# A change to a kernel

A Trainium2 kernel in raw Bass. Each change is traced through the code before it is run; then its result is given, and at the end why.

## The inputs

From the reference program:

~~~python
D_MODEL = 1024
BATCH = 1
SEQ = 512
DEPTH = 1
DEC_BATCH = 8
DEC_SEQ = 16
PAST_LEN = 256
CHUNK = 64
Q_BLOCK = 128
MLSTM_WIDTH = D_MODEL // 2
DIFF_WIDTH = D_MODEL - MLSTM_WIDTH
MLSTM_V_DIM = 128
MLSTM_QK_DIM = MLSTM_V_DIM // 2
N_MLSTM_HEADS = MLSTM_WIDTH // MLSTM_V_DIM
DIFF_V_DIM = 128
DIFF_QK_DIM = DIFF_V_DIM // 2
N_DIFF_HEADS = DIFF_WIDTH // DIFF_V_DIM
ROPE_DIM = DIFF_QK_DIM // 4
ROPE_THETA = 500000.0
D_FF = 2816
N_ADA = 9
NORM_EPS = 1e-6
PROJ_SIZES = (N_MLSTM_HEADS * MLSTM_QK_DIM, N_MLSTM_HEADS * MLSTM_QK_DIM, N_MLSTM_HEADS * MLSTM_V_DIM,
              MLSTM_WIDTH, N_MLSTM_HEADS, N_MLSTM_HEADS,
              N_DIFF_HEADS * 2 * DIFF_QK_DIM, N_DIFF_HEADS * 2 * DIFF_QK_DIM, N_DIFF_HEADS * DIFF_V_DIM)
kernel_name = 'hybrid_mlstm_diffattn_streaming_step'
_drawn_inputs = setup_inputs
def setup_inputs(seed: int = 0) -> dict:
    key = jax.random.key(seed)
    ks = jax.random.split(key, 24)
    f32 = jnp.float32
    def nrm(k, shape, s):
        return jax.random.normal(k, shape, f32) * s
    return {
        'x_prompt': nrm(ks[0], (BATCH, SEQ, D_MODEL), 1.0),
        'x_sample': nrm(ks[1], (DEC_BATCH, DEC_SEQ, D_MODEL), 1.0),
        'cache_k': nrm(ks[2], (DEPTH, DEC_BATCH, PAST_LEN, N_DIFF_HEADS, 2 * DIFF_QK_DIM), 1.0),
        'cache_v': nrm(ks[3], (DEPTH, DEC_BATCH, PAST_LEN, N_DIFF_HEADS, DIFF_V_DIM), 1.0),
        'state_C': nrm(ks[4], (DEPTH, DEC_BATCH, N_MLSTM_HEADS, MLSTM_V_DIM, MLSTM_QK_DIM), 0.3),
        'state_n': nrm(ks[5], (DEPTH, DEC_BATCH, N_MLSTM_HEADS, MLSTM_QK_DIM), 1.0),
        'state_m': nrm(ks[6], (DEPTH, DEC_BATCH, N_MLSTM_HEADS), 0.5),
        'c_prompt': nrm(ks[7], (BATCH, D_MODEL), 1.0),
        'c_sample': nrm(ks[8], (DEC_BATCH, D_MODEL), 1.0),
        'w_ada': nrm(ks[9], (DEPTH, D_MODEL, N_ADA * D_MODEL), D_MODEL ** -0.5),
        'b_ada': nrm(ks[10], (DEPTH, N_ADA * D_MODEL), 0.01),
        'g_norm': 1.0 + nrm(ks[11], (DEPTH, 6, D_MODEL), 0.05),
        'w_ffn1_in': nrm(ks[12], (DEPTH, D_MODEL, 2 * D_FF), D_MODEL ** -0.5),
        'w_ffn1_out': nrm(ks[13], (DEPTH, D_FF, D_MODEL), D_FF ** -0.5),
        'w_in': nrm(ks[14], (DEPTH, D_MODEL, PROJ_WIDTH), D_MODEL ** -0.5),
        'b_igate': nrm(ks[15], (DEPTH, N_MLSTM_HEADS), 0.1),
        'b_fgate': jnp.linspace(3.0, 6.0, N_MLSTM_HEADS, dtype=f32)[None, :] + nrm(ks[16], (DEPTH, N_MLSTM_HEADS), 0.1),
        'g_mlstm': 1.0 + nrm(ks[17], (DEPTH, N_MLSTM_HEADS, MLSTM_V_DIM), 0.05),
        'g_diff': 1.0 + nrm(ks[18], (DEPTH, N_DIFF_HEADS, DIFF_V_DIM), 0.05),
        'lambda_qk': nrm(ks[19], (DEPTH, 4, DIFF_QK_DIM), 0.1),
        'w_out': nrm(ks[20], (DEPTH, D_MODEL, D_MODEL), D_MODEL ** -0.5),
        'w_ffn2_in': nrm(ks[21], (DEPTH, D_MODEL, 2 * D_FF), D_MODEL ** -0.5),
        'w_ffn2_out': nrm(ks[22], (DEPTH, D_FF, D_MODEL), D_FF ** -0.5),
    }
def setup_inputs(seed=0):
    import zlib
    import numpy as np
    out = dict(_drawn_inputs(seed))
    spreads = {}
    factors = {'b_igate': 8.0, 'g_mlstm': 4.234, 'g_diff': 2.87}
    for name, (base, spread) in spreads.items():
        noise = np.random.default_rng([zlib.crc32(name.encode()), seed]).standard_normal(out[name].shape)
        drawn = base * np.exp(spread * noise) if base else spread * noise
        out[name] = __import__('jax').numpy.asarray(drawn.astype(out[name].dtype))
    for name, factor in factors.items():
        out[name] = (out[name] * factor).astype(out[name].dtype)
    return out
~~~

## The kernel

This version passes the check below. Parts that the changes do not touch are left out, as marked.

~~~python
from contextlib import ExitStack
import concourse.bass as bass
from concourse import mybir
P = 128
D = 1024
KT = D // P
SEQ, DB, DS, PAST = 512, 8, 16, 256
TOK = SEQ + DB * DS
NT = TOK // P
NTP = SEQ // P
HALF = TOK // 2
DFF = 2816
FT = DFF // P
NADA = 9
NB = 1 + DB
HM = HD = 4
DQ, DV = 64, 128
# ... lines 18 to 21 left out
UNIT = 2048
ADA_COLS = UNIT // KT
ADA_UNITS = NADA * D // ADA_COLS
ADA_FIRST = 2 * D // ADA_COLS // 2
ADA_OUT = ADA_UNITS - 2 * ADA_FIRST - FT
# ... lines 27 to 35 left out
CI, CMP, CMS, CBM = _col(P), _col(P), _col(P), _col(DB)
CSEL, CS18, CROPE = _col(P), _col(NB), _col(NT * 24)
CHEAD, CPAIR, CONE, CDELTA, CSIGN = _col(HM * P), _col(2 * P), _col(P), _col(HM * DB), _col(2)
CW = _c
# ... lines 40 to 75 left out
def from_zero(eng, turns, body):
    body(0)
    with eng.Fori(1, turns) as t:
        body(t)
# ... lines 80 to 84 left out
KB = 1024
def build(nc, i, o):
    with ExitStack() as ctx:
        base = (nc.sbuf_base + 31) // 32 * 32
        def at(name, off, shape, dt=F32):
            return nc.alloc_sbuf_tensor_at(name, shape, dt, offset=base + off)
        def sem(name):
            return ctx.enter_context(nc.semaphore(name))
        X = at("resid", 0, [P, NT, D])
# ... lines 94 to 100 stand in the diff
        CON = at("const", FIX, [P, CW])
        off = FIX + CW * 4
# ... lines 103 to 111 left out
        MODT = fixed("mod_t", [P, NADA * KT, NB])
        BT = fixed("b_ada_t", [P, NADA * KT])
# ... lines 114 to 116 left out
        CT = fixed("c_t", [P, KT, 32])
        SCA = fixed("scale_t", [P, KT, NB])
# ... lines 119 to 121 left out
        AROW = fixed("mod_rows", [P, 2, ADA_COLS])
# ... lines 123 to 132 left out
        XN = at("x_norm", 138 * KB, [P, NT, D])
# ... lines 134 to 154 left out
        DQT = at("dq_t", M0, [P, HD, TOK]); M0 += 10 * KB
        DKT = at("dk_t", M0, [P, HD, TOK]); M0 += 10 * KB
# ... lines 157 to 205 left out
        PS = ctx.enter_context(nc.psum_tensor("ps", [P, 8, 512], F32))
        ident = CON[:, CI:CI + P]
        small_landed = sem("small_landed")
        x_landed = sem("x_landed")
# ... lines 210 to 220 stand in the diff
        f_mm = [sem(f"f_mm{s}") for s in range(2)]
        f_silu = sem("f_silu")
        f_act = sem("f_act")
# ... lines 224 to 240 left out
        x_norm = sem("x_norm")
        x_tr = sem("x_tr")
        sca_ready = sem("sca_ready")
        v_p = sem("v_p")
        v_s = sem("v_s")
        h_hi = sem("h_hi")
        h_lo = sem("h_lo")
# ... lines 248 to 250 left out
        g_half = sem("g_half")
        g_free = sem("g_free")
        k_sent = [sem(f"k_sent{s}") for s in range(2)]
        g_bank = sem("g_bank")
# ... lines 255 to 338 left out
        w_ada = i["w_ada"].rearrange("l (k p) n -> p (l k) n", p=P)
# ... lines 340 to 344 left out
        x_s = i["x_sample"].rearrange("b s d -> (b s) d")
        k_cache = i["cache_k"].rearrange("l b (k p) h d -> p (l b) k (h d)", p=P)
# ... lines 347 to 354 stand in the diff
            return T[:, s, 0:4 * n].rearrange("p (k n) -> p k n", k=4)
        block = ctx.enter_context(nc.Block())
        @block.sync
        def _(sp):
            sp.dma_start(CON[:, :], i["const"]).then_inc(small_landed, 16)
            sp.dma_start(CALL[0:1, :], i["c_prompt"]).then_inc(small_landed, 16)
            sp.dma_start(CALL[1:NB, :], i["c_sample"]).then_inc(small_landed, 16)
            sp.dma_start(BG[0:NADA * KT, 0, :], i["b_ada"].rearrange("l (r p) -> (l r) p", p=P)).then_inc(small_landed, 16)
# ... lines 363 to 381 stand in the diff
                        for s in range(2):
                            n = (2 * f + half) * OUT_TURNS + t
                            sp.wait_ge(k_hi[s], 2 * n)
# ... lines 385 to 401 stand in the diff
            ffn_out_loads(0)
            def mixer_loads():
                sp.wait_ge(g_bank, 7 * NT)
# ... lines 405 to 409 left out
                sp.dma_start(NNAT[:, :, :].rearrange("b h d -> b (h d)"), i["state_n"].rearrange("l b h d -> (l b) (h d)")).then_inc(mst_landed, 16)
# ... lines 411 to 423 stand in the diff
            for g, (name, c0, n) in enumerate(GROUPS):
# ... lines 425 to 427 left out
                for s in range(2):
                    sp.wait_ge(g_hi[s], g)
                    sp.wait_ge(g_lo[s], g)
                    v = grp_view(RAW, s, n)
# ... lines 432 to 465 left out
            for s in range(2):
                sp.wait_ge(f_hi[s], 2 * FT)
                sp.wait_ge(f_lo[s], 2 * FT)
            ffn_out_loads(1)
            for t in range(NT):
                sp.wait_ge(x_new, 2 * NT + t + 1)
                dst = o["y_prompt"].rearrange("b (t p) d -> (b t) p d", p=P)[t] if t < NTP else o["y_sample"].rearrange("b s d -> (b s) d")
                sp.dma_start(dst, X[:, t, :]).then_inc(y_out, 16)
            sp.wait_ge(y_out, 16 * NT)
        @block.scalar
        def _(act):
# ... lines 477 to 480 left out
            act.activation(CT[:, :, 0:NB], PS[:, 7, 0:KT * NB].rearrange("p (k b) -> p k b", k=KT), ACT.Copy).then_inc(c_silu, 1)
            def norm_rows(p):
                for t in range(NT):
# ... lines 484 to 487 left out
                    act.activation(XN[:, t, :], X[:, t, :], ACT.Square, accum_out=SS[:, 0, t:t + 1]).then_inc(x_sq, 1)
# ... lines 489 to 491 left out
                for t in range(NT - 2, NT):
# ... lines 493 to 512 stand in the diff
                    act.activation(V[:, k % 4, 0:SEQ], PS[:, 4 + k % 2, :], ACT.Identity, bias=shift[:, k, :],
# ... lines 514 to 526 stand in the diff
                act.activation(SIL[:, :].rearrange("p (a n) -> p a n", a=2), PS[:, 0:2, 0:HALF], ACT.Silu).then_inc(f_silu, 1)
            def out_hi(s, t, n):
                act.wait_ge(k_landed[s], 16 * (n + 1))
                act.wait_ge(k_mm[s], n)
                act.activation(WH[:, 0, s * 1024:s * 1024 + 512], RAW[:, 0, s * 1024:s * 1024 + 512], ACT.Copy).then_inc(k_hi[s], 1)
                act.activation(ASTH[:, s, :], ACTT[:, bass.ds(2 * t + s, 1), :].rearrange("p a n -> p (a n)"), ACT.Copy).then_inc(k_hi[s], 1)
            def roots_table():
                act.activation(WARM[:, :], CON[:, CONE:CONE + 1], ACT.Sqrt)
            def gate_evac(r, js):
                for j in js:
                    act.wait_ge(gate_mm, 4 * r + j + 1)
                    act.activation(GATE_BUF[r][2][:, j // 2, 512 * (j % 2):512 * (j % 2) + 512], PS[:, 5 + j % 3, :], ACT.Copy).then_inc(gate_rows, 1)
# ... lines 539 to 545 left out
            def ffn_out(f):
                n0 = 2 * f * OUT_TURNS
                def turn(t, ada=False):
                    out_hi(0, t, n0 + t)
                    if isinstance(t, int) and t == 0:
# ... lines 551 to 557 stand in the diff
                gate_evac(2 * f, range(3))
                turn(ADA_OUT + 2)
                gate_evac(2 * f, [3])
                with act.Fori(ADA_OUT + 3, OUT_TURNS) as t:
                    turn(t)
# ... lines 563 to 566 left out
                with act.Fori(1, OUT_TURNS) as t:
# ... lines 568 to 570 left out
                y_squares(2 * f, 1, out_bank(f, 1))
# ... lines 572 to 587 stand in the diff
            def grp_hi(g, s):
                n = 4 * GROUPS[g][2]
                act.wait_ge(g_landed[s], 16 * (g + 2))
                act.activation(WH[:, s, 0:n], RAW[:, s, 0:n], ACT.Copy).then_inc(g_hi[s], 1)
            for s in range(2):
                act.wait_ge(k_mm[s], 2 * OUT_TURNS)
            norm(1, lambda k: grp_hi(0, k) if k < 2 else None)
            def evac(g, t, out, cols, func=ACT.Copy, scale=1.0):
                act.wait_ge(g_bank, NT * g + t + 1)
                act.activation(out, cols, func, scale=scale).then_inc(g_free, 1)
# ... lines 598 to 602 left out
            def gate_columns():
# ... lines 604 to 608 left out
                act.activation(COLA[:, :, :], PS[:, 7, 0:NT * HM].rearrange("p (t h) -> p t h", t=NT), ACT.Copy).then_inc(cols_exp, 1)
                act.activation(COLE[:, :, :, :].rearrange("p a t h -> p (a t h)"), PS[:, 7, NT * HM:4 * NT * HM], ACT.Exp).then_inc(cols_exp, 1)
            for g in range(7):
                if g < 6:
                    n = 4 * GROUPS[g + 1][2]
                    act.wait_ge(g_landed[0], 16 * (g + 3))
                    act.wait_ge(g_half, g + 1)
                    act.activation(WH[:, 0, 0:n], RAW[:, 0, 0:n], ACT.Copy).then_inc(g_hi[0], 1)
# ... lines 617 to 639 left out
                if g < 6:
                    act.wait_ge(g_landed[1], 16 * (g + 3))
                    act.wait_ge(g_bank, NT * (g + 1))
                    act.activation(WH[:, 1, 0:n], RAW[:, 1, 0:n], ACT.Copy).then_inc(g_hi[1], 1)
                if g == 1:
                    log_forget()
            for c in range(NT):
                act.wait_ge(m_arg, c + 1)
                act.activation(ARG[c % 2][:, :, :], ARG[c % 2][:, :, :], ACT.Exp).then_inc(m_exp, 1)
                for pr in {3: (0,), 4: (1, 2, 3)}.get(c, ()):
                    act.wait_ge(st_tr, pr + 1)
                    act.activation(SCT[:, pr, :, 0:DV], PS[:, 7, :].rearrange("p (h v) -> p h v", h=HM), ACT.Copy).then_inc(st_t, 1)
# ... lines 652 to 696 left out
            def keys_t(b):
# ... lines 698 to 700 left out
                act.activation(KCT[b % 2][:, :, 0:P], PS[:, 6 * (b % 2), :].rearrange("p (h t) -> p h t", h=HD), ACT.Copy).then_inc(s_kta, 1)
            def probs_t(b):
# ... lines 703 to 705 left out
                act.activation(PTS[:, 0:2, :], PS[:, 4, 0:2 * P].rearrange("p (k n) -> p k n", k=2), ACT.Copy).then_inc(s_pt, 1)
                act.activation(PTS[0:DS, 2, :], PS[0:DS, 4, 2 * P:3 * P], ACT.Copy).then_inc(s_pt, 1)
            def out_copy(b):
# ... lines 709 to 711 left out
                for h in range(HD):
                    cols = slice(h * DV, (h + 1) * DV)
# ... lines 714 to 738 left out
            for k in range(KT):
# ... lines 740 to 746 left out
                if k % 4 == 0:
                    act.activation(HTH[:, k:k + 4, SEQ:TOK], PS[:, 7, :].rearrange("p (j t) -> p j t", j=4), ACT.Copy)
                act.activation(HTH[:, k, 0:SEQ], PS[:, 5 + k % 2, :], ACT.Copy).then_inc(hh_hi, 1)
            act.wait_ge(g_half, 8)
            grp_hi(8, 0)
            gate_evac(1, range(4))
            y_squares(1, 0, lambda t: (g_bank, NT * 7 + t + 1))
            grp_hi(8, 1)
            roots_table()
# ... lines 756 to 766 stand in the diff
            residual(2)
        @block.tensor
        def _(pe):
            def mm(out, lhsT, rhs, start=True, stop=True):
                return pe.matmul(out, lhsT, rhs, start=start, stop=stop)
            pe.wait_ge(small_landed, 16 * 5)
            pe.wait_ge(c_silu, 1)
            for k in range(KT):
                q = pe.transpose(PS[:, 7, k * NB:(k + 1) * NB], CSI[:, k * P:(k + 1) * P], ident[0:NB, 0:NB])
            q.then_inc(c_tr, 1)
            pe.transpose(PS[:, 6, 0:NADA * KT], BG[0:NADA * KT, 0, :], ident[0:NADA * KT, 0:NADA * KT])
# ... lines 778 to 805 stand in the diff
                    if k < KT:
                        if k >= 2:
                            pe.wait_ge(v_p, KT * p + k - 1)
                            pe.wait_ge(v_s, KT * p + k - 1)
                        for t in range(NT):
                            dst = PS[:, 4 + k % 2, t * P:(t + 1) * P] if t < NTP else PS[:, 6 + k % 2, 0:P]
# ... lines 812 to 835 stand in the diff
                pe.wait_ge(f_lo[s], n + 1)
                pe.wait_ge(f_act if s else f_silu, n)
                for k in range(KT):
                    q = ffn_block(s, k)
                q.then_inc(f_mm[s], 1)
# ... lines 841 to 853 left out
            def ffn_out(f):
                for half in range(2):
                    n0 = (2 * f + half) * OUT_TURNS
                    def free(t):
# ... lines 858 to 861 left out
                        elif t == 2:
# ... lines 863 to 871 stand in the diff
                                out_mm(s, n).then_inc(k_mm[s], 1)
                    if half == 0:
                        if f == 0:
# ... lines 875 to 888 stand in the diff
                        turns(ADA_OUT + 2, OUT_TURNS - 1)
# ... lines 890 to 895 left out
            def gate_mms(r, js):
                pe.wait_ge(gate_bc, 2 * (r + 1))
                for j in js:
                    if j == 3:
                        pe.wait_ge(gate_rows, 4 * r + 1)
# ... lines 901 to 919 stand in the diff
                    pe.wait_ge(g_lo[half], 1)
                wh, wl = grp_view(WH, half, n), grp_view(WL, half, n)
                for t in range(NTP):
                    th, tl = (T[:, k, t * P:(t + 1) * P] for T in (HTH, HTL))
                    mm(PS[:, t, 0:n], th, wh[:, k % 4, :], k == 0, False)
                    mm(PS[:, t, 0:n], th, wl[:, k % 4, :], False, False)
                    q = mm(PS[:, t, 0:n], tl, wh[:, k % 4, :], False, k == KT - 1)
                    if k == KT - 1:
                        q.then_inc(g_bank, 1)
            norm(1, project_block)
            def project(g, s, t):
# ... lines 931 to 936 left out
                wh, wl = grp_view(WH, s, n), grp_view(WL, s, n)
# ... lines 938 to 952 left out
            def gate_transposes():
                pe.wait_ge(g_free, NT)
                for c in range(2):
                    for t in range(NT):
                        dst = PS[0:HM, 5 + c, t * P:(t + 1) * P] if t < NTP else PS[0:HM, 7, c * P:(c + 1) * P]
# ... lines 958 to 975 left out
            def segment_weights():
# ... lines 977 to 982 left out
                pe.transpose(PS[0:DB, 7, 40:44], WSR[:, 40:48], ident[0:HM, 0:HM]).then_inc(seg_mm, 1)
# ... lines 984 to 1168 left out
            def s_out(b):
# ... lines 1170 to 1175 left out
                mm(PS[:, 5, :], PTS[0:DS, 2, :], VN[b % 3][:, :], False, True).then_inc(s_o, 1)
# ... lines 1177 to 1186 left out
            def output_block(k):
# ... lines 1188 to 1191 left out
                wh, wl = grp_view(WH, half, n), grp_view(WL, half, n)
                for t in range(NT):
# ... lines 1194 to 1197 left out
                    if k == KT - 1:
                        q.then_inc(g_bank, 1)
                        if t == 0:
                            gate_mms(1, [3])
                if k == 3:
                    q.then_inc(g_half, 1)
# ... lines 1204 to 1225 left out
            for s in range(2):
                for t in range(NT):
# ... lines 1228 to 1230 left out
                    if s == 1:
                        q.then_inc(g_bank, 1)
                if s == 0:
# ... lines 1234 to 1241 stand in the diff
            ffn_out(1)
        @block.vector
        def _(dve):
            link = chain(dve, dvec)
            dve.memset(CT[:, :, NB:32], 0.0).then_inc(c_ready, 1)
            dve.wait_ge(c_tr, 2)
            dve.tensor_copy(BT[:, :], PS[:, 6, 0:NADA * KT]).then_inc(c_ready, 1)
            dve.tensor_copy(GT[:, :], PS[:, 6, P:P + 6 * KT]).then_inc(c_ready, 1)
            dve.wait_ge(c_ready, 3)
            def split_lo(dst, raw, hi):
                return dve.tensor_tensor(dst, raw, hi.bitcast(F32), ALU.subtract)
            def inverse_mean(col, squares, count, done):
                dve.wait_ge(squares, count)
                if col:
                    link(dve.tensor_tensor(SS[:, 1, :], SS[:, 1, :], SS[:, 2, :], ALU.add))
                link(dve.tensor_scalar(SS[:, col, :], SS[:, col, :], 1.0 / D, EPS, ALU.mult, ALU.add))
                dve.reciprocal(SS[:, col, :], SS[:, col, :]).then_inc(done, 1)
            def norm_rows(p):
                inverse_mean(0, x_sq, NT * (p + 1), x_ms)
                dve.wait_ge(x_rstd, p + 1)
# ... lines 1262 to 1290 stand in the diff
                        dve.wait_ge(h_lo, KT * p + k - 3)
                    link(dve.tensor_tensor(v, tr, sc, ALU.mult))
# ... lines 1293 to 1305 stand in the diff
                dve.tensor_tensor(ACTT[:, bass.ds(m, 1), :].rearrange("p m (a n) -> p (m a) n", a=2), SIL[:, :].rearrange("p (a n) -> p a n", a=2),
                                  PS[:, 2:4, 0:HALF], ALU.mult).then_inc(f_act, 1)
            def out_lo(s, t, n):
                dve.wait_ge(k_hi[s], 2 * n + 1)
                w = slice(s * 1024, s * 1024 + 512)
                split_lo(WL[:, 0, w], RAW[:, 0, w], WH[:, 0, w]).then_inc(k_lo[s], 1)
                dve.wait_ge(k_hi[s], 2 * n + 2)
                split_lo(ASTL[:, s, :], ACTT[:, bass.ds(2 * t + s, 1), :].rearrange("p a n -> p (a n)"), ASTH[:, s, :]).then_inc(k_lo[s], 1)
            def y_gated(r, half):
                for t in range(NT):
# ... lines 1316 to 1318 left out
                    cols = slice(half * 512, (half + 1) * 512)
                    dve.tensor_tensor(Y[:, t, cols], PS[:, t, :], GATE_BUF[r][2][:, t // NTP, cols], ALU.mult).then_inc(y_copied, 1)
            def gate(r):
                w = 1.0 if r == 1 else 0.5
                dve.scalar_tensor_tensor(GATE[:, :, :], mod(3 * r + 2), w, gain(2 * r + 1), ALU.mult, ALU.mult).then_inc(gate_t, 1)
            def ffn_out(f):
                n0 = 2 * f * OUT_TURNS
                def turn(t, ada=False):
# ... lines 1327 to 1338 stand in the diff
                out_lo(0, 0, n0)
                y_gated(2 * f, 0)
                out_lo(1, 0, n0)
                with dve.Fori(1, OUT_TURNS) as t:
# ... lines 1343 to 1345 left out
            def residual(r):
                inverse_mean(1, y_sq, 2 * NT * (r + 1), y_ms)
                dve.wait_ge(y_rstd, r + 1)
# ... lines 1349 to 1371 stand in the diff
                n = 4 * GROUPS[g][2]
                dve.wait_ge(g_hi[s], g + 1)
                split_lo(WL[:, s, 0:n], RAW[:, s, 0:n], WH[:, s, 0:n]).then_inc(g_lo[s], 1)
            norm(1, lambda k: grp_lo(0, k - 1) if k in (1, 2) else None)
            def rope(n):
# ... lines 1377 to 1379 left out
                tab = CON[:, CROPE + 24 * t:CROPE + 24 * t + 24].rearrange("p (x a j) -> p x a j", x=1, j=8)
                cos, nsin, sin = (tab[:, :, a, :].to_broadcast([P, 2 * HD, 8]) for a in range(3))
# ... lines 1382 to 1385 left out
                dve.tensor_tensor(x[:, :, 0:2, :], R1[:, n % 2, :, :, :], R2[:, n % 2, :, :, :], ALU.add).then_inc(rope_done, 1)
            def rope_copy(n):
                dve.wait_ge(rope_tr, n + 1)
                dst = DKT if n >= NT else DQT
                t = n % NT
                dve.tensor_copy(dst[:, :, t * P:(t + 1) * P], PS[:, 5 + n % 2, :].rearrange("p (h t) -> p h t", h=HD)).then_inc(rope_t, 1)
# ... lines 1392 to 1394 left out
            def gate_rows_in():
                dve.wait_ge(gates_tr, 1)
                dve.wait_ge(gb_landed, 16 * 3)
                dve.tensor_scalar(ROWA[:, 0:SEQ], PS[0:HM, 5, :], WSR[:, 8:9], None, ALU.add).then_inc(gates_row, 1)
                dve.tensor_scalar(ROWA[:, SEQ:TOK], PS[0:HM, 7, 0:P], WSR[:, 8:9], None, ALU.add).then_inc(gates_row, 1)
                dve.tensor_scalar(ROWB[:, 0:SEQ], PS[0:HM, 6, :], WSR[:, 9:10], None, ALU.add).then_inc(gates_row, 1)
                dve.tensor_scalar(ROWB[:, SEQ:TOK], PS[0:HM, 7, P:2 * P], WSR[:, 9:10], None, ALU.add).then_inc(gates_row, 1)
            def row_chain():
# ... lines 1403 to 1433 left out
                dve.tensor_tensor(sseg(ROWI), col(0, DB).to_broadcast([HM, DB, DS]), sseg(ROWM), ALU.subtract).then_inc(rows_ready, 1)
# ... lines 1435 to 1587 left out
            def p_combine(n):
# ... lines 1589 to 1594 left out
                dve.scalar_tensor_tensor(p0, p1, MX[:, m + 7:m + 8], p0, ALU.mult, ALU.add).then_inc(p_comb, 1)
# ... lines 1596 to 1613 left out
            for b in range(DB):
# ... lines 1615 to 1626 left out
                dve.tensor_scalar(MR[:, :], CON[:, CSEL:CSEL + P], MX[:, m + 3:m + 4], LS[:, 5:6], ALU.mult, ALU.mult).then_inc(s_mr, 1)
# ... lines 1628 to 1632 left out
            for k in range(KT):
                if k == 2:
                    heads_ms(HR[:, 1, NTP, :], 2 * NT)
                    dve.wait_ge(hd_rstd, 3)
                    for h in range(HD):
                        cols = slice(h * DV, (h + 1) * DV)
                        q = dve.scalar_tensor_tensor(HDF[:, NTP, cols], HDF[:, NTP, cols], HR[:, 1, NTP, h:h + 1], GH[:, 512 + h * DV:512 + (h + 1) * DV], ALU.mult, ALU.mult)
# ... lines 1640 to 1646 left out
            grp_lo(8, 1)
# ... lines 1648 to 1656 stand in the diff
            ffn_act(FT - 2, 2 * FT - 2)
            ffn_lo(1, 2 * FT - 1)
            out_lo(0, 0, 2 * OUT_TURNS)
            ffn_act(FT - 1, 2 * FT - 1)
# ... lines 1661 to 1665 left out
        def _(pool):
            def gate_broadcast(r):
                gp, gs, _ = GATE_BUF[r]
                pool.wait_ge(gate_t, r + 1)
                pool.tensor_copy(gp[:, :, :], GATE[:, :, 0:1].to_broadcast([P, KT, P])).then_inc(gate_bc, 1)
# ... lines 1671 to 1742 left out
def kernel(**inputs):
# ... lines 1744 to 1753 left out
    ins["const"] = nc.dram_tensor("in_const", (P, CW), F32, kind="ExternalInput").ap()
# ... lines 1755 to 1759 left out
~~~

## The check

Each version is built for the chip and then run in the instruction-level simulator with its race detector on. The run must end, and the outputs must be finite and agree with the reference within bounds. A version can fail by a data race, a semaphore race, a deadlock, NaN or inf, wrong values, a read of memory that it has not written, or a refusal by the build. The simulator fills memory that was never written with NaN and refuses most reads of bytes that still belong to an earlier tile. The race detector takes semaphore waits and drains, with what follows from them, as order. Queue order serves between TensorE's matmuls and transposes, except in the row-tile case below; on another engine it does not order a compute instruction's write after an earlier compute instruction's read, whatever the distance. It also counts as data races, when nothing orders them, two engines on one PSUM bank and 32-partition quadrant, reads included; two matmuls from different row tiles of one tiling mode into one bank and quadrant; and two Pool instructions in which different Q7 cores both read or both write the same 16 partitions, the cores being counted from each operand's start partition. A wait on an engine's compute instruction covers its earlier compute instructions. Most reads of SBUF or PSUM bytes last written under another tensor's name are refused, padding included.

## Change 1, to the kernel above

~~~diff
--- before.py
+++ after.py
@@ -94,7 +94,7 @@
         HTH = at("h_t_hi", 20 * KB, [P, KT, TOK], F32R)
         HTL = at("h_t_lo", 40 * KB, [P, KT, TOK], F32R)
         RAW = at("w_raw", 60 * KB, [P, 2, UNIT])
-        RAW_START = [at(f"w_raw_start{u}", (20 + 8 * u if u < 5 else 128 + 8 * u) * KB, [P, UNIT]) for u in range(2 * ADA_FIRST)]
+        RAW_START = [at(f"w_raw_start{u}", kb * KB, [P, UNIT]) for u, kb in enumerate((108, 116, 124, 168, 176, 184, 76, 92))]
         WH = at("w_hi", 76 * KB, [P, 2, UNIT], F32R)
         WL = at("w_lo", 92 * KB, [P, 2, UNIT], F32R)
         FIX = 193 * KB
@@ -210,11 +210,16 @@
         c_silu = sem("c_silu")
         c_tr = sem("c_tr")
         c_ready = sem("c_ready")
-        a_landed = [sem(f"a_landed{s}") for s in range(2)]
-        a_mm = [sem(f"a_mm{s}") for s in range(2)]
-        a_row = [sem(f"a_row{s}") for s in range(2)]
-        a_tr = [sem(f"a_tr{s}") for s in range(2)]
-        a_mod = [sem(f"a_mod{s}") for s in range(2)]
+        e_landed = [sem(f"e_landed{s}") for s in range(2)]
+        e_mm = sem("e_mm")
+        e_row = sem("e_row")
+        e_tr = sem("e_tr")
+        e_mod = sem("e_mod")
+        a_landed = sem("a_landed")
+        a_mm = sem("a_mm")
+        a_row = sem("a_row")
+        a_tr = sem("a_tr")
+        a_mod = sem("a_mod")
         f_landed = [sem(f"f_landed{s}") for s in range(2)]
         f_hi = [sem(f"f_hi{s}") for s in range(2)]
         f_lo = [sem(f"f_lo{s}") for s in range(2)]
@@ -347,8 +352,8 @@
         v_cache = i["cache_v"].rearrange("l b (k p) h d -> p (l b) k (h d)", p=P)
         def unit_view(flat):
             return flat.rearrange("p (k n) -> p k n", k=KT)
-        def ffn_view(T, s):
-            return T[:, 0, s * 1024:(s + 1) * 1024].rearrange("p (k n) -> p k n", k=KT)
+        def ffn_view(T, s, slot=0):
+            return T[:, slot, s * 1024:(s + 1) * 1024].rearrange("p (k n) -> p k n", k=KT)
         def out_view(T, s):
             return T[:, 0, s * 1024:s * 1024 + 512]
         def grp_view(T, s, n):
@@ -363,19 +368,22 @@
             sp.dma_start(BG[0:6 * KT, 1, :], i["g_norm"].rearrange("l g (k p) -> (l g k) p", p=P)).then_inc(small_landed, 16)
             sp.dma_start(X[:, 0:NTP, :], x_p).then_inc(x_landed, 16)
             sp.dma_start(X[:, NTP, :], x_s).then_inc(x_landed, 16)
-            def ada_load(s, unit, n):
-                sp.wait_ge(a_mm[s], n)
-                sp.dma_start(unit_view(RAW[:, s, :]), w_ada[:, :, bass.ds(unit * ADA_COLS, ADA_COLS)]).then_inc(a_landed[s], 16)
-            for unit in range(2 * ADA_FIRST):
-                s, n = unit % 2, unit // 2
-                if n:
-                    sp.wait_ge(a_landed[s], 16 * n)
-                sp.dma_start(unit_view(RAW_START[unit][:, :]), w_ada[:, :, unit * ADA_COLS:(unit + 1) * ADA_COLS]).then_inc(a_landed[s], 16)
+            def ada_load(n):
+                sp.wait_ge(a_mm, n)
+                sp.dma_start(unit_view(RAW[:, 1, :]), w_ada[:, :, bass.ds((2 * ADA_FIRST + n) * ADA_COLS, ADA_COLS)]).then_inc(a_landed, 16)
             def ffn_in_loads(f, m, n):
                 for s in range(2):
                     sp.wait_ge(f_hi[s], n)
                     sp.wait_ge(f_lo[s], n)
                     sp.dma_start(ffn_view(RAW, s), ffn_in[f][:, :, bass.ds(m * P + s * DFF, P)]).then_inc(f_landed[s], 16)
+            for n in range(ADA_FIRST):
+                for s in range(2):
+                    if n:
+                        sp.wait_ge(e_landed[s], 16 * n)
+                    unit = n + ADA_FIRST * s
+                    sp.dma_start(unit_view(RAW_START[2 * n + s][:, :]), w_ada[:, :, unit * ADA_COLS:(unit + 1) * ADA_COLS]).then_inc(e_landed[s], 16)
+                if n == 0:
+                    ffn_in_loads(0, 0, 0)
             def ffn_out_loads(f):
                 for half in range(2):
                     def turn(t, ada=False):
@@ -385,17 +393,17 @@
                             sp.wait_ge(k_lo[s], 2 * n)
                             sp.dma_start(out_view(RAW, s), ffn_out[f][bass.ds((2 * t + s) * P, P), half * 512:(half + 1) * 512]).then_inc(k_landed[s], 16)
                             if ada and s == 0:
-                                ada_load(1, 2 * ADA_FIRST + FT + t, ADA_FIRST + FT + t)
+                                ada_load(FT + t)
                     if f == 0 and half == 0:
                         from_zero(sp, ADA_OUT, lambda t: turn(t, True))
                         with sp.Fori(ADA_OUT, OUT_TURNS) as t:
                             turn(t)
                     else:
                         from_zero(sp, OUT_TURNS, turn)
-            def turn(m):
+            ada_load(0)
+            with sp.Fori(1, FT) as m:
                 ffn_in_loads(0, m, m)
-                ada_load(1, 2 * ADA_FIRST + m, ADA_FIRST + m)
-            from_zero(sp, FT, turn)
+                ada_load(m)
             for s in range(2):
                 sp.wait_ge(f_hi[s], FT)
                 sp.wait_ge(f_lo[s], FT)
@@ -411,13 +419,13 @@
                 sp.wait_ge(n_mm, 1)
                 sp.dma_start(GH[:, 0:512], i["g_mlstm"].rearrange("l h v -> l (h v)").to_broadcast([P, 512])).then_inc(g_lam_landed, 16)
                 sp.dma_start(GH[:, 512:1024], i["g_diff"].rearrange("l h v -> l (h v)").to_broadcast([P, 512])).then_inc(g_lam_landed, 16)
-            sp.wait_ge(a_mod[1], ADA_FIRST + FT + ADA_OUT)
+            sp.wait_ge(a_mod, FT + ADA_OUT)
             sp.dma_start(LAM[:, :, :].rearrange("p a d -> p (a d)"), i["lambda_qk"].rearrange("l a d -> l (a d)").to_broadcast([P, 4 * DQ])).then_inc(g_lam_landed, 16)
             with nc.allow_non_contiguous_dma(reason="a few numbers"):
                 sp.dma_start(WSR[:, 0:DB], i["state_m"].rearrange("l b h -> (l h) b")).then_inc(gb_landed, 16)
                 sp.dma_start(WSR[:, 8:9], i["b_igate"].rearrange("l h -> h l")).then_inc(gb_landed, 16)
                 sp.dma_start(WSR[:, 9:10], i["b_fgate"].rearrange("l h -> h l")).then_inc(gb_landed, 16)
-            sp.wait_ge(a_mm[1], ADA_FIRST + FT + ADA_OUT)
+            sp.wait_ge(a_mm, FT + ADA_OUT)
             for s in range(2):
                 sp.wait_ge(k_hi[s], 4 * OUT_TURNS)
                 sp.wait_ge(k_lo[s], 4 * OUT_TURNS)
@@ -493,20 +501,27 @@
                     act.activation(XN[:, t, :], X[:, t, :], ACT.Copy, scale=RS[:, 0, t:t + 1]).then_inc(x_norm, 1)
             act.wait_ge(c_tr, 2)
             norm_rows(0)
-            def ada_row(s, n):
-                act.wait_ge(a_mm[s], n + 1)
-                act.wait_ge(a_tr[s], n)
-                act.activation(AROW[:, s, :], PS[:, 4 + s, 0:ADA_COLS], ACT.Copy).then_inc(a_row[s], 1)
-            for unit in range(2 * ADA_FIRST):
-                ada_row(unit % 2, unit // 2)
+            def ada_row(n):
+                act.wait_ge(a_mm, n + 1)
+                act.wait_ge(a_tr, n)
+                act.activation(AROW[:, 1, :], PS[:, 5, 0:ADA_COLS], ACT.Copy).then_inc(a_row, 1)
             def norm(p, between=None):
-                act.wait_ge(sca_ready, p + 1)
+                if p:
+                    act.wait_ge(sca_ready, ADA_FIRST + p)
                 def hi(k):
                     act.wait_ge(v_s, KT * p + k + 1)
                     act.wait_ge(v_p, KT * p + k + 1)
                     act.activation(HTH[:, k, :], V[:, k % 4, :], ACT.Copy).then_inc(h_hi, 1)
                 shift = MODT[:, 3 * p * KT:(3 * p + 1) * KT, 0:1]
                 for k in range(KT):
+                    in_pairs = p == 0 and k % 2 == 0
+                    if in_pairs:
+                        if k:
+                            hi(k - 1)
+                        act.wait_ge(e_mm, k // 2 + 1)
+                        act.wait_ge(e_tr, k // 2)
+                        act.activation(AROW[:, :, :].rearrange("p s n -> p (s n)"), PS[:, 7, :], ACT.Copy).then_inc(e_row, 1)
+                        act.wait_ge(sca_ready, k // 2 + 1)
                     act.wait_ge(x_tr, KT * p + k + 1)
                     if k >= 4:
                         act.wait_ge(h_lo, KT * p + k - 3)
@@ -514,13 +529,13 @@
                                    scale=SCA[:, k, 0:1]).then_inc(v_p, 1)
                     if between:
                         between(k)
-                    if k >= 1:
+                    if k >= 1 and not in_pairs:
                         hi(k - 1)
                 hi(KT - 1)
-            def ffn_hi(s, n):
+            def ffn_hi(s, n, slot=0):
                 act.wait_ge(f_landed[s], 16 * (n + 1))
-                act.wait_ge(f_mm[s], n)
-                act.activation(WH[:, 0, s * 1024:(s + 1) * 1024], RAW[:, 0, s * 1024:(s + 1) * 1024], ACT.Copy).then_inc(f_hi[s], 1)
+                w = slice(s * 1024, (s + 1) * 1024)
+                act.activation(WH[:, slot, w], RAW[:, 0, w], ACT.Copy).then_inc(f_hi[s], 1)
             def ffn_silu(n):
                 act.wait_ge(f_mm[0], n + 1)
                 act.wait_ge(f_act, n)
@@ -551,7 +566,7 @@
                         act.wait_ge(f_mm[1], (f + 1) * FT)
                     out_hi(1, t, n0 + t)
                     if ada:
-                        ada_row(1, ADA_FIRST + FT + t)
+                        ada_row(FT + t)
                 from_zero(act, ADA_OUT, lambda t: turn(t, f == 0))
                 turn(ADA_OUT)
                 turn(ADA_OUT + 1)
@@ -572,16 +587,19 @@
             def residual(r):
                 act.wait_ge(y_ms, r + 1)
                 act.activation(RS[:, 1, :], SS[:, 1, :], ACT.Sqrt).then_inc(y_rstd, 1)
+            norm(0, lambda k: ffn_hi(k, 0, 1) if k < 2 else None)
+            act.wait_ge(e_mm, ADA_FIRST)
             for s in range(2):
-                act.wait_ge(a_mm[s], ADA_FIRST)
-            norm(0, lambda k: ffn_hi(k, 0) if k < 2 else None)
-            def turn(m):
-                if not isinstance(m, int):
-                    for s in range(2):
-                        ffn_hi(s, m)
+                ffn_hi(s, 1)
+            for m in range(2):
                 ffn_silu(m)
-                ada_row(1, ADA_FIRST + m)
-            from_zero(act, FT, turn)
+                ada_row(m)
+            with act.Fori(2, FT) as m:
+                for s in range(2):
+                    act.wait_ge(f_mm[s], m)
+                    ffn_hi(s, m)
+                ffn_silu(m)
+                ada_row(m)
             ffn_out(0)
             residual(0)
             norm_rows(1)
@@ -756,11 +774,15 @@
             y_squares(1, 1, lambda t: (g_bank, NT * 8 + t + 1))
             residual(1)
             norm_rows(2)
-            act.wait_ge(g_half, 9)
-            norm(2, lambda k: ffn_hi(k, FT) if k < 2 else None)
-            ffn_silu(FT)
-            with act.Fori(FT + 1, 2 * FT) as n:
+            act.wait_ge(g_bank, NT * 9)
+            norm(2, lambda k: ffn_hi(k, FT, 1) if k < 2 else None)
+            for s in range(2):
+                ffn_hi(s, FT + 1)
+            for n in range(2):
+                ffn_silu(FT + n)
+            with act.Fori(FT + 2, 2 * FT) as n:
                 for s in range(2):
+                    act.wait_ge(f_mm[s], n)
                     ffn_hi(s, n)
                 ffn_silu(n)
             ffn_out(1)
@@ -778,28 +800,20 @@
             pe.transpose(PS[:, 6, P:P + 6 * KT], BG[0:6 * KT, 1, :], ident[0:6 * KT, 0:6 * KT]).then_inc(c_tr, 1)
             pe.wait_ge(c_silu, 2)
             pe.wait_ge(c_ready, 3)
-            def ada_mm(s, n, raw=None):
-                pe.wait_ge(a_landed[s], 16 * (n + 1))
-                pe.wait_ge(a_row[s], n)
-                w = unit_view(RAW[:, s, :] if raw is None else raw)
+            def ada_strips(dst, w):
                 for k in range(KT):
-                    strip = slice(32 * (k % 4), 32 * (k % 4) + 32)
-                    q = mm(PS[strip, 4 + s, 0:ADA_COLS], CT[:, k, :], w[:, k, :], k < 4, k >= 4)
-                q.then_inc(a_mm[s], 1)
-            def ada_tr(s, n):
-                pe.wait_ge(a_row[s], n + 1)
-                pe.wait_ge(a_mod[s], n)
+                    q = mm(dst(slice(32 * (k % 4), 32 * (k % 4) + 32)), CT[:, k, :], w[:, k, :], k < 4, k >= 4)
+                return q
+            def ada_mm(n):
+                pe.wait_ge(a_landed, 16 * (n + 1))
+                pe.wait_ge(a_row, n)
+                ada_strips(lambda strip: PS[strip, 5, 0:ADA_COLS], unit_view(RAW[:, 1, :])).then_inc(a_mm, 1)
+            def ada_tr(n):
+                pe.wait_ge(a_row, n + 1)
+                pe.wait_ge(a_mod, n)
                 for j in range(2):
-                    q = mm(PS[:, 6 + s, j * NB:(j + 1) * NB], AROW[:, s, j * P:(j + 1) * P], CON[:, CS18:CS18 + NB])
-                q.then_inc(a_tr[s], 1)
-            for unit in range(2 * ADA_FIRST + 2):
-                if unit < 2 * ADA_FIRST:
-                    ada_mm(unit % 2, unit // 2, RAW_START[unit][:, :])
-                if unit >= 2:
-                    ada_tr(unit % 2, unit // 2 - 1)
-            for s in range(2):
-                pe.wait_ge(a_row[s], ADA_FIRST)
-                pe.wait_ge(a_mod[s], ADA_FIRST)
+                    q = mm(PS[:, 7, j * NB:(j + 1) * NB], AROW[:, 1, j * P:(j + 1) * P], CON[:, CS18:CS18 + NB])
+                q.then_inc(a_tr, 1)
             def norm(p, product):
                 pe.wait_ge(x_norm, NT * (p + 1))
                 for k in range(KT + 3):
@@ -812,24 +826,53 @@
                             q = pe.transpose(dst, XN[:, t, k * P:(k + 1) * P], ident)
                         q.then_inc(x_tr, 1)
                     if k >= 3:
-                        pe.wait_ge(h_hi, KT * p + k - 2)
-                        pe.wait_ge(h_lo, KT * p + k - 2)
                         product(k - 3)
-            def ffn_block(s, k):
-                wh, wl = ffn_view(WH, s), ffn_view(WL, s)
+            def first_norm(product):
+                for n in range(ADA_FIRST + 1):
+                    if n < ADA_FIRST:
+                        pe.wait_ge(e_mod, 2 * n)
+                        for s in range(2):
+                            pe.wait_ge(e_landed[s], 16 * (n + 1))
+                            q = ada_strips(lambda strip: PS[strip, 7, s * ADA_COLS:(s + 1) * ADA_COLS], unit_view(RAW_START[2 * n + s][:, :]))
+                        q.then_inc(e_mm, 1)
+                    if n:
+                        product(2 * n - 2)
+                    if n < ADA_FIRST:
+                        pe.wait_ge(e_row, n + 1)
+                        for s in range(2):
+                            for j in range(2):
+                                q = mm(PS[:, 7, (2 * s + j) * NB:(2 * s + j + 1) * NB], AROW[:, s, j * P:(j + 1) * P], CON[:, CS18:CS18 + NB])
+                        q.then_inc(e_tr, 1)
+                        if n == 0:
+                            pe.wait_ge(x_norm, NT)
+                        pe.wait_ge(v_p, 2 * n)
+                        pe.wait_ge(v_s, 2 * n)
+                        for k in (2 * n, 2 * n + 1):
+                            pe.transpose(PS[:, 6, (k % 2) * P:(k % 2 + 1) * P], XN[:, NTP, k * P:(k + 1) * P], ident)
+                        for k in (2 * n, 2 * n + 1):
+                            for t in range(NTP):
+                                q = pe.transpose(PS[:, 4 + k % 2, t * P:(t + 1) * P], XN[:, t, k * P:(k + 1) * P], ident)
+                            q.then_inc(x_tr, 1)
+                    if n:
+                        product(2 * n - 1)
+            def ffn_block(s, k, slot=0):
+                wh, wl = ffn_view(WH, s, slot), ffn_view(WL, s, slot)
                 for w, h, first, last in ((wh, HTH, True, False), (wh, HTL, False, False), (wl, HTH, False, True)):
                     for a in range(2):
                         q = mm(PS[:, 2 * s + a, 0:HALF], w[:, k, :], h[:, k, a * HALF:(a + 1) * HALF],
                                k == 0 and first, k == KT - 1 and last)
                 return q
-            def ffn_first(n):
+            def ffn_first(p, n):
                 def product(k):
-                    if k == 0:
-                        pe.wait_ge(f_hi[0], n + 1)
-                        pe.wait_ge(f_lo[0], n + 1)
-                    q = ffn_block(0, k)
-                    if k == KT - 1:
-                        q.then_inc(f_mm[0], 1)
+                    pe.wait_ge(h_hi, KT * p + k + 1)
+                    pe.wait_ge(h_lo, KT * p + k + 1)
+                    for s in range(2):
+                        if k == 0:
+                            pe.wait_ge(f_hi[s], n + 1)
+                            pe.wait_ge(f_lo[s], n + 1)
+                        q = ffn_block(s, k, 1)
+                        if k == KT - 1:
+                            q.then_inc(f_mm[s], 1)
                 return product
             def ffn_mm(s, n):
                 pe.wait_ge(f_hi[s], n + 1)
@@ -863,9 +906,9 @@
                             pe.wait_ge(f_act, (f + 1) * FT)
                     def with_ada(n, start=False):
                         out_mm(0, n, start=start, before=free if start else None).then_inc(k_mm[0], 1)
-                        ada_mm(1, ADA_FIRST + FT + n)
+                        ada_mm(FT + n)
                         out_mm(1, n).then_inc(k_mm[1], 1)
-                        ada_tr(1, ADA_FIRST + FT + n)
+                        ada_tr(FT + n)
                     def turns(first, end):
                         with pe.Fori(n0 + first, n0 + end) as n:
                             for s in range(2):
@@ -875,14 +918,14 @@
                             with_ada(0, True)
                             with pe.Fori(1, ADA_OUT) as n:
                                 with_ada(n)
-                            pe.wait_ge(a_row[1], ADA_FIRST + FT + ADA_OUT)
+                            pe.wait_ge(a_row, FT + ADA_OUT)
                         else:
                             out_mm(0, n0, start=True, before=free).then_inc(k_mm[0], 1)
                             out_mm(1, n0).then_inc(k_mm[1], 1)
                             turns(1, ADA_OUT)
                         turns(ADA_OUT, ADA_OUT + 1)
                         if f == 0:
-                            pe.wait_ge(a_mod[1], ADA_FIRST + FT + ADA_OUT)
+                            pe.wait_ge(a_mod, FT + ADA_OUT)
                         gate_mms(2 * f, range(3))
                         turns(ADA_OUT + 1, ADA_OUT + 2)
                         gate_mms(2 * f, [3])
@@ -901,19 +944,20 @@
                     for k in range(4):
                         q = pe.transpose(PS[:, 5 + j % 3, k * P:(k + 1) * P], GATE_BUF[r][j // 2][:, 4 * (j % 2) + k, :], ident)
                     q.then_inc(gate_mm, 1)
-            norm(0, ffn_first(0))
-            def rest_of_turn(m):
-                ada_mm(1, ADA_FIRST + m)
-                ffn_mm(1, m)
-                ada_tr(1, ADA_FIRST + m)
-            rest_of_turn(0)
+            first_norm(ffn_first(0, 0))
+            ada_mm(0)
+            ada_tr(0)
             with pe.Fori(1, FT) as m:
                 ffn_mm(0, m)
-                rest_of_turn(m)
+                ada_mm(m)
+                ffn_mm(1, m)
+                ada_tr(m)
             ffn_out(0)
             pe.wait_ge(gate_rows, 4)
             pe.wait_ge(y_copied, 2 * NT)
             def project_block(k):
+                pe.wait_ge(h_hi, KT + k + 1)
+                pe.wait_ge(h_lo, KT + k + 1)
                 half, n = k // 4, GROUPS[0][2]
                 if k % 4 == 0:
                     pe.wait_ge(g_hi[half], 1)
@@ -1234,8 +1278,8 @@
                     q.then_inc(g_half, 1)
             pe.wait_ge(y_copied, 4 * NT)
             pe.wait_ge(f_silu, FT)
-            norm(2, ffn_first(FT))
-            ffn_mm(1, FT)
+            pe.wait_ge(f_act, FT)
+            norm(2, ffn_first(2, FT))
             with pe.Fori(FT + 1, 2 * FT) as n:
                 ffn_mm(0, n)
                 ffn_mm(1, n)
@@ -1262,29 +1306,40 @@
                 for t in range(NT - 2):
                     dve.tensor_scalar(XN[:, t, :], X[:, t, :], RS[:, 0, t:t + 1], None, ALU.mult).then_inc(x_norm, 1)
             norm_rows(0)
-            def ada_mod(s, unit, n):
-                dve.wait_ge(a_tr[s], n + 1)
-                dve.tensor_tensor(MODT[:, bass.ds(2 * unit, 2), :], PS[:, 6 + s, 0:2 * NB].rearrange("p (j b) -> p j b", j=2),
-                                  BT[:, bass.ds(2 * unit, 2)].rearrange("p (j b) -> p j b", b=1).to_broadcast([P, 2, NB]), ALU.add).then_inc(a_mod[s], 1)
-            for unit in range(2 * ADA_FIRST):
-                ada_mod(unit % 2, unit, unit // 2)
+            def add_bias(unit, cols):
+                return dve.tensor_tensor(MODT[:, bass.ds(2 * unit, 2), :], cols.rearrange("p (j b) -> p j b", j=2),
+                                         BT[:, bass.ds(2 * unit, 2)].rearrange("p (j b) -> p j b", b=1).to_broadcast([P, 2, NB]), ALU.add)
+            def ada_mod(n):
+                dve.wait_ge(a_tr, n + 1)
+                add_bias(2 * ADA_FIRST + n, PS[:, 7, 0:2 * NB]).then_inc(a_mod, 1)
             def gain(g):
                 return GT[:, g * KT:(g + 1) * KT].rearrange("p (k b) -> p k b", b=1).to_broadcast([P, KT, NB])
             def mod(j):
                 return MODT[:, j * KT:(j + 1) * KT, :]
-            def mods_known(units0, units1):
-                dve.wait_ge(a_mod[0], units0)
-                dve.wait_ge(a_mod[1], units1)
             def norm(p, between=None):
-                dve.scalar_tensor_tensor(SCA[:, :, :], mod(3 * p + 1), 1.0, gain(2 * p), ALU.add, ALU.mult).then_inc(sca_ready, 1)
-                dve.wait_ge(sca_ready, p + 1)
+                if p:
+                    dve.scalar_tensor_tensor(SCA[:, :, :], mod(3 * p + 1), 1.0, gain(2 * p), ALU.add, ALU.mult).then_inc(sca_ready, 1)
+                    dve.wait_ge(sca_ready, ADA_FIRST + p)
                 def lo(k):
                     dve.wait_ge(h_hi, KT * p + k + 1)
                     split_lo(HTL[:, k, :], V[:, k % 4, :], HTH[:, k, :]).then_inc(h_lo, 1)
+                def pair_known(n):
+                    two = slice(2 * n, 2 * n + 2)
+                    dve.wait_ge(e_tr, n + 1)
+                    for s in range(2):
+                        add_bias(n + ADA_FIRST * s, PS[:, 7, 2 * s * NB:2 * (s + 1) * NB]).then_inc(e_mod, 1)
+                    dve.wait_ge(e_mod, 2 * (n + 1))
+                    dve.scalar_tensor_tensor(SCA[:, two, :], mod(1)[:, two, :], 1.0, gain(0)[:, two, :], ALU.add, ALU.mult).then_inc(sca_ready, 1)
+                    dve.wait_ge(sca_ready, n + 1)
                 for k in range(KT):
+                    in_pairs = p == 0 and k % 2 == 0
+                    if in_pairs:
+                        if k:
+                            lo(k - 1)
+                        pair_known(k // 2)
                     dve.wait_ge(x_tr, KT * p + k + 1)
                     v = V[:, k % 4, SEQ:TOK].rearrange("p (b s) -> p b s", b=DB)
-                    tr = PS[:, 6 + k % 2, 0:P].rearrange("p (b s) -> p b s", b=DB)
+                    tr = (PS[:, 6, (k % 2) * P:(k % 2 + 1) * P] if p == 0 else PS[:, 6 + k % 2, 0:P]).rearrange("p (b s) -> p b s", b=DB)
                     sc = SCA[:, k, 1:NB].rearrange("p (b s) -> p b s", s=1).to_broadcast([P, DB, DS])
                     sh = mod(3 * p)[:, k, 1:NB].rearrange("p (b s) -> p b s", s=1).to_broadcast([P, DB, DS])
                     if k >= 4:
@@ -1293,13 +1348,13 @@
                     dve.tensor_tensor(v, v, sh, ALU.add).then_inc(v_s, 1)
                     if between:
                         between(k)
-                    if k >= 1:
+                    if k >= 1 and not in_pairs:
                         lo(k - 1)
                 lo(KT - 1)
-            def ffn_lo(s, n):
+            def ffn_lo(s, n, slot=0):
                 dve.wait_ge(f_hi[s], n + 1)
                 w = slice(s * 1024, (s + 1) * 1024)
-                split_lo(WL[:, 0, w], RAW[:, 0, w], WH[:, 0, w]).then_inc(f_lo[s], 1)
+                split_lo(WL[:, slot, w], RAW[:, 0, w], WH[:, slot, w]).then_inc(f_lo[s], 1)
             def ffn_act(m, n):
                 dve.wait_ge(f_mm[1], n + 1)
                 dve.wait_ge(f_silu, n + 1)
@@ -1327,12 +1382,12 @@
                     if not (isinstance(t, int) and t == 0):
                         out_lo(0, t, n0 + t)
                     if ada:
-                        ada_mod(1, 2 * ADA_FIRST + FT - 1 + t, ADA_FIRST + FT - 1 + t)
+                        ada_mod(FT - 1 + t)
                     out_lo(1, t, n0 + t)
                 from_zero(dve, ADA_OUT, lambda t: turn(t, f == 0))
                 turn(ADA_OUT)
                 if f == 0:
-                    ada_mod(1, ADA_UNITS - 1, ADA_FIRST + FT + ADA_OUT - 1)
+                    ada_mod(FT + ADA_OUT - 1)
                 with dve.Fori(ADA_OUT + 1, OUT_TURNS) as t:
                     turn(t)
                 n0 += OUT_TURNS
@@ -1349,23 +1404,26 @@
                 dve.wait_ge(y_copied, 2 * NT * (r + 1))
                 for t in range(NT):
                     dve.scalar_tensor_tensor(X[:, t, :], Y[:, t, :], RS[:, 1, t:t + 1], X[:, t, :], ALU.mult, ALU.add).then_inc(x_new, 1)
-            mods_known(ADA_FIRST, ADA_FIRST)
-            norm(0, lambda k: ffn_lo(k - 1, 0) if k in (1, 2) else None)
-            ffn_lo(0, 1)
-            with dve.Fori(1, FT - 1) as m:
+            norm(0, lambda k: ffn_lo(k - 1, 0, 1) if k in (1, 2) else None)
+            for s in range(2):
+                ffn_lo(s, 1)
+            ffn_act(0, 0)
+            ada_mod(0)
+            ffn_lo(0, 2)
+            with dve.Fori(2, FT - 1) as m:
                 ffn_act(m - 1, m - 1)
                 ffn_lo(1, m)
-                ada_mod(1, 2 * ADA_FIRST - 1 + m, ADA_FIRST - 1 + m)
+                ada_mod(m - 1)
                 ffn_lo(0, m + 1)
             ffn_act(FT - 2, FT - 2)
             ffn_lo(1, FT - 1)
-            ada_mod(1, 2 * ADA_FIRST + FT - 2, ADA_FIRST + FT - 2)
+            ada_mod(FT - 2)
             out_lo(0, 0, 0)
             ffn_act(FT - 1, FT - 1)
-            mods_known(ADA_FIRST, ADA_FIRST + FT - 1)
+            dve.wait_ge(a_mod, FT - 1)
             gate(0)
             ffn_out(0)
-            mods_known(ADA_FIRST, ADA_FIRST + FT + ADA_OUT)
+            dve.wait_ge(a_mod, FT + ADA_OUT)
             residual(0)
             norm_rows(1)
             def grp_lo(g, s):
@@ -1648,9 +1706,12 @@
             y_gated(1, 1)
             residual(1)
             norm_rows(2)
-            norm(2, lambda k: ffn_lo(k - 1, FT) if k in (1, 2) else None)
-            ffn_lo(0, FT + 1)
-            with dve.Fori(1, FT - 1) as m:
+            norm(2, lambda k: ffn_lo(k - 1, FT, 1) if k in (1, 2) else None)
+            for s in range(2):
+                ffn_lo(s, FT + 1)
+            ffn_act(0, FT)
+            ffn_lo(0, FT + 2)
+            with dve.Fori(2, FT - 1) as m:
                 ffn_act(m - 1, FT + m - 1)
                 ffn_lo(1, FT + m)
                 ffn_lo(0, FT + m + 1)
~~~

### Trace

1. Hunks in order.
- `RAW_START` moves to KB 108, 116, 124, 168, 176, 184, 76 and 92, 8 KB each.
- Semaphores: `e_landed[2]`, `e_mm`, `e_row`, `e_tr`, `e_mod` are new; the `a_*` lists become single semaphores.
- `ffn_view` gains a `slot`.
- Sync: loads are paired (units n and n+4), the first ffn-in load follows pair 0, and `ada_load(n)` always goes to `RAW[:, 1, :]`. The later `a_mod`/`a_mm` counts drop `ADA_FIRST`.
- Scalar: `ada_row(n)` reads bank 5; `norm(0)` evacuates bank 7 into `AROW` per pair; `ffn_hi` takes a slot and loses its `f_mm` wait, which goes into the loops.
- Tensor: `ada_strips`, `first_norm`, and `ffn_first` on both halves in slot 1; the `h_hi`/`h_lo` waits move into the products.
- Vector: `add_bias`, `pair_known`, slots in `ffn_lo`, and new turn orders, for pass 2 as well.

2. Constants. `ADA_COLS` = 2048/8 = 256, `ADA_UNITS` = 36, `ADA_FIRST` = 2048/256//2 = 4, `FT` = 22, `ADA_OUT` = 36-8-22 = 6. Late units are 8 + n with n = 0..27, so the last is 35. `ada_load(FT + t)` with t = 0..5 reaches n = 27. The count agrees with `FT + ADA_OUT` = 28.

3. Does the new placement collide with `WH` or `WL`? `WH` slots lie at 76-84 and 84-92, `WL` slots at 92-100 and 100-108. Pair 3 (indices 6 and 7) sits in slot 0 of each. The first ffn weights use slot 1, clear of both. Slot 0 is first written by `ffn_hi(s, 1)` after `act.wait_ge(e_mm, ADA_FIRST)`, and `WL` slot 0 by `ffn_lo(s, 1)` after `f_hi[s]` reaches 2. Those waits cover the strip reads. What else lives at 108-132 stands in left-out lines, so nothing is concluded there.

4. Mapping. `RAW_START[2 * n + s]` holds unit n + 4s. `add_bias(n + ADA_FIRST * s, ...)` writes `MODT` rows 2n, 2n+1 for shift and 8+2n, 8+2n+1 for scale. `SCA[:, two, :]` uses `mod(1)` rows 2n, 2n+1, which are the rows just written, behind `dve.wait_ge(e_mod, 2 * (n + 1))`. The values match.

5. Accumulation bits in bank 7. Each strip is one quadrant; k = 0..3 start and k = 4..7 add. The s = 0 group finishes before s = 1 starts in columns 256-511. The Trainium skill's PSUM page says a starting matmul clears bits over the bank and quadrant but not the data, so the completed s = 0 sums survive. The four small matmuls after `e_row` are single-shot groups at columns 0-35.

6. Bank ownership for the pairs. Strips of pair n wait `e_mod` 2n, after the vector reads of pair n-1. The small matmuls wait `e_row` n+1, after the scalar read. Transposes into banks 4, 5 and 6 wait `v_p` and `v_s` at 2n, after both reads of the preceding pair. Bank 6 is filled for both k before the first `x_tr` increment. No PSUM overlap shows in these lines.

7. Now progress, pair 0. Tensor: strips, `e_mm` = 1, waits `e_row` 1. Scalar at k = 0: `e_mm` 1 met, `e_tr` 0 met, evacuates, `e_row` = 1, waits `sca_ready` 1. Tensor: `e_tr` = 1, then transposes, `x_tr` = 2. Vector at k = 0: `pair_known(0)` passes `e_tr` 1, raises `e_mod` to 2 and `sca_ready` to 1, then `v_s` = 1; `between(0)` is empty. Scalar: `v_p` = 1, then `ffn_hi(0, 0, 1)` makes `f_hi[0]` = 1.

8. At k = 1. Scalar: `v_p` = 2, `ffn_hi(1, 0, 1)` makes `f_hi[1]` = 1, `hi(0)` makes `h_hi` = 1. Vector: `v_s` = 2, `between(1)` runs `ffn_lo(0, 0, 1)`, so `f_lo[0]` = 1; `lo(0)` makes `h_lo` = 1. `f_lo[1]` is still 0.

9. At k = 2, vector. `in_pairs` holds, so `lo(k - 1)` gives `h_lo` = 2, and `pair_known(1)` runs with `dve.wait_ge(e_tr, n + 1)`, that is 2. Only afterwards does `between(2)` run `ffn_lo(1, 0, 1)`, the first increment of `f_lo[1]`: the lambda reads `ffn_lo(k - 1, 0, 1) if k in (1, 2)`.

10. Tensor at n = 1. `e_mod` 2 is met; strips, `e_mm` = 2. Then `if n: product(2 * n - 2)` runs `product(0)` before the small matmuls that increment `e_tr`. Does `product(0)` need `f_lo[1]`? Its loop `for s in range(2)` has, at k == 0, `pe.wait_ge(f_lo[s], n + 1)` with n = 0. With s = 0 it passes (`h_hi`, `h_lo`, `f_hi[0]` and `f_lo[0]` are all at least 1). With s = 1 it needs `f_lo[1]` >= 1, which stands at 0.

11. Can anything else release it? `f_lo` is raised only in `ffn_lo`; the next such calls, `ffn_lo(s, 1)`, follow the whole vector norm. `e_tr` is raised only in `first_norm`, after `product(0)` at n = 1. Tensor waits for vector's `f_lo[1]`; vector waits for tensor's second `e_tr`. Scalar evacuates pair 1 (`e_row` = 2) and then waits `sca_ready` 2, also from vector. Sync can load pairs 2 and 3, `ada_load(0)` and half 0 of turn 1, then stops at `f_lo[1]` >= 1. The cycle closes on every schedule.

12. Does the same cycle occur in pass 2? There `norm(2, ...)` issues transposes for k = 2 before `product(0)` at k = 3, and vector's k = 2 needs only `x_tr` 3 of the pass, so it would progress. The fault belongs to the first pass alone.

13. Weighing. The placement's unseen neighbours remain unknown, while banks, mapping and counts closed. The cycle between `pe.wait_ge(f_lo[s], n + 1)` for s = 1 and `dve.wait_ge(e_tr, n + 1)` for n = 1 is certain and is met in the second pair, before nearly all later work. The forecast is a deadlock, whether found at build or when the simulator stops.

Verdict before the run: it deadlocks (chance of passing: 2 in 100).

### Result

The version deadlocked.

~~~text
DeadlockException: Deadlock detected!
simulate(): machine quiescent with 45 timeline(s) still parked — deadlock:
  core 0 I-1864: parked on SemWait { wait: SyncWait { sync_type: semaphore, id: 121, ant_name: Some("f_lo1"), wait_mode: sem_ge_imm, wait_value: Some(1), wait_reg: None }, receive_overhead_ns: 29 }
  core 0 I-5403: parked on SemWait { wait: SyncWait { sync_type: semaphore, id: 109, ant_name: Some("e_tr"), wait_mode: sem_ge_imm, wait_value: Some(2), wait_reg: None }, receive_overhead_ns: 7 }
[cut]
~~~

## Trying a fix

Steps 9 to 11 already found this. The message, cut after two entries, shows `f_lo1` awaited at 1 by `product(0)` and `e_tr` at 2 by `pair_known(1)`. The repair can raise `f_lo[1]` before the vector engine's k = 2, keeping the paired norm.

~~~diff
--- before.py
+++ after.py
@@ -1405,5 +1405,5 @@
                 for t in range(NT):
                     dve.scalar_tensor_tensor(X[:, t, :], Y[:, t, :], RS[:, 1, t:t + 1], X[:, t, :], ALU.mult, ALU.add).then_inc(x_new, 1)
-            norm(0, lambda k: ffn_lo(k - 1, 0, 1) if k in (1, 2) else None)
+            norm(0, lambda k: ffn_lo(k, 0, 1) if k < 2 else None)
             for s in range(2):
                 ffn_lo(s, 1)
~~~

Both low halves now come at k = 0 and 1, where `f_hi[s]` depends only on the loaded weights and on `v_p` of the same k. So `product(0)` passes before `e_tr` 2, and `product(1)` gets its second `h_lo` from the `lo` before `pair_known(1)`. Later pairs and turns 1 to 3 trace through. The main risk is the one hidden so far: what the left-out lines place at KB 108 to 132. Chance of passing: 80 in 100.

The patched version passed the check.

The run confirms that the cycle is gone and that the change passes with the weights' neighbours in left-out lines as they are; the patched version was not run on a chip. The patch cures the fault and keeps the paired norm. It orders slightly more than the trace asks for: VectorE's k = 1 now follows `f_hi[0]`, though moving only half 1 to k = 1 was needed. The lambda of `norm(2, ...)` needs no mending. The entries of the message above name no engine. That TensorE stands at `product(0)` comes from the code.

## Why change 1 failed

The rule that decides the case comes from the code: a wait cannot pass when every increment that could satisfy it stands, through the other engine's wait, behind that same wait.

In the passing kernel the product waited on half 0 only, and the eight modulation units that `norm(0)` uses were complete before it. A chip would hang too (not run); the Trainium skill's page on debugging hangs lists unsatisfiable semaphore waits as a cause.

The trace in hindsight. Steps 9 to 11 decided it, and they hold.

Step 3 left open the neighbours at 108-132 KB, in left-out lines, and did not ask about those at 168-192 KB, which the printed lines do not show either. The patched version's pass settles both for the simulator, as it does the bank and mapping checks of steps 4 to 6; it settles nothing about the chip. Step 12's claim that the last pass progresses agrees with that pass, since the patch leaves `norm(2, ...)` unchanged.

To carry over. When a consumer is moved ahead of a step that its producer's engine waits for, list every semaphore the consumer now waits on, the newly added half included, and check that each increment it needs from that engine is issued before that engine's first wait that only a step behind the consumer can satisfy.
